# A change to a kernel

A Trainium2 kernel in raw Bass. Each change is traced through the code before it is run; then its result is given, and at the end why.

## The inputs

From the reference program:

~~~python
D_MODEL = 1024
BATCH = 1
SEQ = 256
DEPTH = 2
DEC_BATCH = 8
DEC_SEQ = 4
PAST_LEN = 2048
PAGE_SIZE = 128
N_A_LAYERS = (DEPTH + 1) // 2
N_B_LAYERS = DEPTH // 2
N_VRES = max(N_B_LAYERS - 1, 0)
CHUNK = 128
A_WIDTH = 2 * D_MODEL
A_GROUPS = 8
A_GROUP_DIM = A_WIDTH // A_GROUPS
HEAD_DIM = 64
N_HEADS = D_MODEL // HEAD_DIM
LORA_W = 64
LORA_A = 64
LORA_V = 32
LORA_G = 160
D_FF = 2816
N_EXPERTS = 8
TOP_K = 2
RMS_EPS = 1e-6
LN_EPS = 1e-5
GN_EPS = 64e-5
kernel_name = "gmlp_chunk_rwkv7_hybrid_step"
~~~

The reference program's inputs, by name, type and shape:

~~~text
x_prompt: float32 [1, 256, 1024]
x_sample: float32 [8, 4, 1024]
state_shift: float32 [1, 8, 1024]
state_wkv: float32 [1, 8, 16, 64, 64]
norm_mix_g: float32 [2, 1024]
norm_ffn_g: float32 [2, 1024]
norm_out_g: float32 [1024]
a_w_in: float32 [1, 1024, 4096]
a_b_in: float32 [1, 4096]
a_ln_g: float32 [1, 2048]
a_ln_b: float32 [1, 2048]
a_w_s: float32 [1, 8, 128, 128]
a_b_s: float32 [1, 8, 128]
a_w_out: float32 [1, 2048, 1024]
b_mu: float32 [1, 6, 1024]
b_w_rkv: float32 [1, 3, 1024, 1024]
b_w0: float32 [1, 1024]
b_w1: float32 [1, 1024, 64]
b_w2: float32 [1, 64, 1024]
b_a0: float32 [1, 1024]
b_a1: float32 [1, 1024, 64]
b_a2: float32 [1, 64, 1024]
b_v0: float32 [0, 1024]
b_v1: float32 [0, 1024, 32]
b_v2: float32 [0, 32, 1024]
b_g1: float32 [1, 1024, 160]
b_g2: float32 [1, 160, 1024]
b_k_k: float32 [1, 1024]
b_k_a: float32 [1, 1024]
b_r_k: float32 [1, 16, 64]
b_lnx_g: float32 [1, 1024]
b_lnx_b: float32 [1, 1024]
b_w_out: float32 [1, 1024, 1024]
f_w_gate: float32 [1, 1024, 2816]
f_w_up: float32 [1, 1024, 2816]
f_w_down: float32 [1, 2816, 1024]
m_router: float32 [1, 1024, 8]
m_w_gate: float32 [1, 8, 1024, 2816]
m_w_up: float32 [1, 8, 1024, 2816]
m_w_down: float32 [1, 8, 2816, 1024]
~~~

## The kernel

This version passes the check below. Parts that the changes do not touch are left out, as marked.

~~~python
from contextlib import ExitStack
import concourse.bass as bass
from concourse import mybir
ALU = mybir.AluOpType
ACT = mybir.ActivationFunctionType
AX_X = mybir.AxisListType.X
F32 = mybir.dt.float32
F32R = mybir.dt.float32r
I32 = mybir.dt.int32
U32 = mybir.dt.uint32
P = 128
D, DC = 1024, 8
# ... lines 13 to 15 left out
TILES = ((0, 128), (128, 128), (256, 32))
# ... lines 17 to 21 left out
E_, CAP = 8, 96
# ... lines 23 to 27 left out
RING = 4
# ... lines 29 to 32 left out
EPIECES = 33
ALL = E_ * EPIECES
def trunk_kernel(nc, a, out):
    with ExitStack() as ctx:
# ... lines 37 to 40 left out
        banks = [ctx.enter_context(nc.psum_tensor(f"bank{i}", [P, 512], F32)) for i in range(8)]
# ... lines 42 to 46 left out
        ones = sb("ones", [P, P])
# ... lines 48 to 115 left out
        xtk = sb("xtk", [P, 3, D])
        yS = sb("yS", [P, D])
        sgE = sb("sgE", [P, 512])[0:CAP]
        outg = sb("outg", [P, D])
        hS = sb("hS", [P, 2, 512])[0:CAP]
        Sx = sb("Sx", [P, 3, 2 * CAP])
        Sx0 = sb("Sx0", [P, 3, CAP], F32R)
# ... lines 123 to 183 left out
        X = view(B[0] + 2048, D, "p (h t) -> p h t", h=H)
# ... lines 185 to 214 left out
        def eview(off, n, pattern=None, parts=P, **kw):
            return view(off, n, pattern, parts=parts, mem=emem, **kw)
        tri = eview(0, P)
        slots_i = eview(128, CAP)
        exp_i = eview(224, E_)
        rbase = 256
# ... lines 221 to 223 left out
        top, topi, topf = rt3(1), rt3(2, U32), rt3(3)
        oh1, oh2, chosen, place, wts = rt3(4), rt3(5), rt3(6), rt3(7), rt3(8)
        most = eview(rbase + 300, 2)
        most_i = eview(rbase + 302, 1).bitcast(I32)
        tokid = eview(rbase + 304, 3)
        pk = eview(rbase + 308, 6, "p (i k) -> p i k", i=3)
        pk1, pk2, pk3 = [eview(rbase + 316 + 8 * k, 6, "p (i k) -> p i k", i=3) for k in range(3)]
        ci = eview(rbase + 340, 6, "p (i k) -> p i k", i=3).bitcast(I32)
        ixi = eview(rbase + 348, E_).bitcast(I32)
        ost = eview(rbase + 356, 9, "p (k i) -> p k i", k=3)
        w7 = eview(rbase + 476, 9, "p (k i) -> p k i", k=3)
        ost2 = eview(rbase + 486, 3)
        lnT, rinvT, slot_w = eview(760, 3), eview(764, 3), eview(768, 1, parts=CAP)
# ... lines 237 to 247 stand in the diff
            v_tr v_evac v_aggr std_ready v_rstd v_norm mix_ready mix_done ao_ready ffg_ready ffu_ready
            sg_ready hf_ready fd_ready masks end_tr end_rows shift_out xx_ready mx_ready
            lo1_ready lo1_done lo2_ready lo2_done kvr_ready kvr_done kk_raw kk_sq kn_ready kn_root kk_chain
# ... lines 251 to 253 left out
            gn_root gn_add g_ready yg_ready wo_ready r_const edge_rows r_logit r_chain r_exp r_sel r_pos r_most x0_rows x0_high
            h_tr h_act h_dve e_sx e_ix e_it e_rows e_xtr e_xga e_xgd e_piece e_hi e_lo e_sg e_he e_htr e_hh e_hl e_ya e_yd
            e_yout hrow_out c_chain c_idx c_in c_add o_next o_std chunkv_out y_out q_pe q_act q_dve q_pool exp_ready scaled r_done rows_in
            vec2_in x_sq x_scaled last_sx""".split():
# ... lines 258 to 302 left out
        for n, (loads, _, _) in enumerate(pieces):
# ... lines 304 to 328 left out
        def norm_root(k):
            nc.scalar.wait_ge(S["norm_sum"], k)
            nc.scalar.activation(rt[:, :], banks[6][:, 0:T], ACT.Sqrt, bias=eps[:, 0:1],
                                 scale=1.0 / D).then_inc(S["rms_ready"], 1)
        def norm_act(k, sq):
# ... lines 334 to 336 left out
            nc.scalar.activation(rt[:, :], banks[6][:, 0:T], ACT.Ln, bias=eps[:, 0:1],
                                 scale=1.0 / D).then_inc(S["rms_ready"], 1)
# ... lines 339 to 438 left out
        def main(rd):
            return isinstance(rd, int)
# ... lines 441 to 458 left out
        def _(sp):
# ... lines 460 to 462 left out
            def stream(lo, hi):
                for n in range(lo, hi):
                    if n >= RING:
                        _, name, value = pieces[n - RING]
# ... lines 467 to 474 left out
            sp.dma_start(lnB, a["a_ln_b"].to_broadcast([P, AW])).then_inc(S["rows_in"], 16)
            sp.dma_start(bsB[:, :, 0:P], a["a_b_s"].to_broadcast([P, G, P])).then_inc(S["rows_in"], 16)
# ... lines 477 to 487 left out
            for p in range(DC):
                rows = a["state_wkv"][0, :, 2 * p:2 * p + 2].rearrange("(q x) h i j -> x i q h j", x=2)
                for x in range(2):
                    for h2 in range(2):
                        sp.dma_start(nat[p][64 * x:64 * x + 64, :, h2], rows[x][:, :, h2]).then_inc(S["nat_in"], 16)
            for st in steps:
# ... lines 494 to 499 left out
                if st[0] == "q_st":
                    p = st[1]
                    q_wait(sp, "q_so", p)
                    rows = out["wkv_sample"][0, :, 2 * p:2 * p + 2].rearrange("(q x) h i j -> x i q h j", x=2)
                    for x in range(2):
                        for h2 in range(2):
                            sp.dma_start(rows[x][:, :, h2], nat[p][64 * x:64 * x + 64, :, h2]).then_inc(S["q_out"], 16)
# ... lines 507 to 515 left out
            def e_round(rd):
                for g in range(ALL):
                    if g > EPIECES and g % EPIECES == 12:
                        y_store(rd, g // EPIECES - 1)
                    if main(rd) and g == RING:
                        sp.wait_ge(S["wo_ready"], DC)
                    if main(rd) and g == 18:
                        rows_store()
                    expert_load(sp, rd, g)
                if not main(rd):
# ... lines 526 to 532 stand in the diff
                dst = out["y_sample"].rearrange("b t d -> (b t) d") if i == 2 else out["y_prompt"][0, P * i:P * i + P, :]
                sp.dma_start(dst, ytk[0:n, i, 0, :]).then_inc(S["y_out"], 16)
            e_round(0)
            sp.wait_ge(S["r_most"], 2)
            with sp.If(sp.value_load(most_i[0:1, 0:1], min_val=0, max_val=T) > CAP):
                with sp.Fori(0, 2) as ps:
                    e_round(ps + 1)
                for i in range(3):
                    sp.wait_ge(S["h_dve"], 3 + i + 1)
                    store(i)
            with sp.Else():
# ... lines 544 to 550 stand in the diff
            sp.wait_ge(S["q_out"], 64 * DC)
            sp.wait_ge(S["st_out"], 16)
            sp.wait_ge(S["y_out"], 16 * 3)
        @block.gpsimd
        def _(pool):
            g = nc.gpsimd
            count = [0]
            def step(ins):
                count[0] += 1
                ins.then_inc(S["pool_order"], 1)
                pool.wait_ge(S["pool_order"], count[0])
            step(g.memset(ident[:, :], 0.0))
            g.affine_select(out=ident[:, :], in_=ident[:, :], compare_op=ALU.not_equal, fill=1.0, base=0,
                            pattern=[[-1, P]], channel_multiplier=1).then_inc(S["const"], 1)
            g.memset(ones[:, :], 1.0).then_inc(S["const"], 1)
# ... lines 566 to 642 left out
            for c in range(DC):
                g.tensor_scalar(bonT[:, c, :], bonT[:, c, :], vcol("b_lnx_b", c), None, ALU.add).then_inc(S["gn_add"], 1)
# ... lines 645 to 668 left out
            g.memset(chosen, 0.0).then_inc(S["r_const"], 1)
            g.memset(place, 0.0).then_inc(S["r_const"], 1)
# ... lines 671 to 673 left out
            g.memset(pk, 0.0).then_inc(S["r_const"], 1)
            g.memset(topf, 0.0).then_inc(S["r_const"], 1)
# ... lines 676 to 681 left out
            step(g.memset(yS[0:1, :], 0.0))
            for e in (LAST, E_):
                pool.dma_start(Dy[CAP * e:CAP * e + 1, :], yS[0:1, :]).then_inc(S["edge_rows"], 16)
            pool.dma_start(outg[:, :], a["norm_out_g"].rearrange("(o n) -> o n", o=1).to_broadcast([P, D])) \
                .then_inc(S["edge_rows"], 16)
            for c in range(DC):
                pool.wait_ge(S["r_chain"], c + 1)
                g.tensor_tensor(yT[:, c, :], yT[:, c, :], bonT[:, c, :], ALU.add).then_inc(S["gn_add"], 1)
# ... lines 690 to 705 stand in the diff
                                         in_offset=bass.IndirectOffsetOnAxis(ap=ixi[0:CAP, e:e + 1], axis=0)) \
                        .then_inc(S["e_rows"], 16)
                pool.wait_ge(S["c_idx"], rd + 1)
                if rd:
                    pool.wait_ge(S["e_yout"], rd * 16 * E_ + 16 * LAST)
                    pool.wait_ge(S["e_piece"], rd * ALL + ALL)
                else:
                    pool.wait_ge(S["e_yout"], 16 * LAST)
                    pool.wait_ge(S["e_xtr"], 2 * E_)
                rows = (E_ if rd else LAST) * CAP + 1
                for i, (_, n) in enumerate(TILES):
# ... lines 717 to 726 left out
            pool.wait_ge(S["r_most"], 2)
# ... lines 728 to 732 left out
        def _(act):
# ... lines 734 to 736 left out
            for i, (_, n) in enumerate(TILES):
                if i == 1:
                    act.wait_ge(landed[RING + 1], 16)
                    nc.scalar.activation(xsq[:, 1, :], xtok[:, 1, :], ACT.Square, accum_out=xstat[:, 0, 1:2]).then_inc(S["x_in"], 1)
# ... lines 741 to 743 left out
                nc.scalar.activation(xstat[0:n, 1, i:i + 1], xstat[0:n, 0, i:i + 1], ACT.Sqrt, bias=eps[0:n, 0:1],
                                     scale=1.0 / D).then_inc(S["std_ready"], 1)
# ... lines 746 to 749 left out
            def a_w_high(n):
# ... lines 751 to 754 left out
                nc.scalar.activation(inW[n % 3], a_raw(n), ACT.Copy).then_inc(S["f_hi"], 1)
# ... lines 756 to 898 left out
            for n in range(18):
                act.wait_ge(S["tk_tr"], n + 1)
                m, i, q = n // 6, n % 6 // 2, n % 2
                rows = TILES[i][1]
                dst = Kk[SB, 2] if (m, i) == (1, 2) else tok[0:rows, (0, 2, 1)[m], i]
                s_.activation(dst[:, 512 * q:512 * q + 512], banks[4 + n % 2][0:rows, :], ACT.Copy).then_inc(S["tk_act"], 1)
            for st in steps:
# ... lines 906 to 914 left out
                elif k == "t1":
                    _, i, m = st
# ... lines 917 to 994 left out
            def e_x_high(rd, e):
                for j in range(2):
                    act.wait_ge(S["e_xtr"], rd * 2 * E_ + (2 * e + j + 1))
                    s_.activation(xgH[:, 4 * j:4 * j + 4, CAP * (e % 2):CAP * (e % 2) + CAP],
                                  banks[2 + j][:, 0:4 * CAP].rearrange("p (c s) -> p c s", c=4),
                                  ACT.Copy).then_inc(S["e_xga"], 1)
            def e_result(rd, e):
                act.wait_ge(S["e_piece"], rd * ALL + (e + 1) * EPIECES)
# ... lines 1003 to 1006 left out
                s_.activation(yS[0:CAP, 0:512], banks[4][0:CAP, :], ACT.Copy).then_inc(S["e_ya"], 1)
# ... lines 1008 to 1013 left out
            def row_copy(n):
                act.wait_ge(S["f_xl"], ROW_XL + n + 1)
                i, q = n % 3, n // 3
                rows = TILES[i][1]
                s_.activation(xtk[0:rows, i, 512 * q:512 * q + 512], banks[ROWS_AT[n]][0:rows, :], ACT.Copy) \
                    .then_inc(S["h_act"], 1)
# ... lines 1020 to 1039 left out
            for rows, lo, hi in ((P, 0, 2), (SMP, 2, 3)):
                s_.activation(lnT[0:rows, lo:hi], banks[2][0:rows, lo:hi], ACT.Ln, bias=eps[0:rows, 0:1],
                              scale=1.0 / D).then_inc(S["rms_ready"], 1)
            act.wait_ge(S["rms_ready"], 4)
            for rows, lo, hi in ((P, 0, 2), (SMP, 2, 3)):
                s_.activation(rinvT[0:rows, lo:hi], lnT[0:rows, lo:hi], ACT.Exp, scale=-0.5).then_inc(S["rinv_ready"], 1)
            row_copy(5)
            act.wait_ge(S["r_sel"], 2)
# ... lines 1048 to 1055 stand in the diff
                    e_w_high(rd, 1)
                    e_x_high(rd, 0)
                for g in range(ALL):
                    e, i = g // EPIECES, g % EPIECES
                    if i == 0 and e:
                        e_result(rd, e - 1)
                    if i in SILU_AT:
                        q = SILU_AT.index(i)
                        act.wait_ge(S["e_piece"], rd * ALL + g)
# ... lines 1065 to 1071 stand in the diff
                        act.wait_ge(S["e_htr"], rd * 6 * E_ + (6 * e + q + 1))
                        s_.activation(hH[:, 4 * q:4 * q + nb, :], banks[6 + q % 2][:, 0:nb * CAP]
# ... lines 1074 to 1079 stand in the diff
                    if main(rd) and e == LAST and i == 24:
                        s_.activation(w7[:, 2, 0:1], eps[:, 0:1], ACT.Sqrt)
                        act.wait_ge(S["e_yout"], 16 * LAST)
# ... lines 1083 to 1087 left out
            def last_evict():
                act.wait_ge(S["last_sx"], 6)
                s_.activation(yS[0:CAP, 0:512], banks[4][0:CAP, :], ACT.Copy).then_inc(S["e_ya"], 1)
                act.wait_ge(S["e_piece"], ALL)
                s_.activation(yS[0:CAP, 512:1024], banks[5][0:CAP, :], ACT.Copy).then_inc(S["e_yd"], 1)
            with act.If(act.value_load(most_i[0:1, 0:1], min_val=0, max_val=T) > CAP):
# ... lines 1094 to 1104 left out
            with act.Else():
                act.wait_ge(S["last_sx"], 6)
                s_.activation(yS[0:CAP, 0:512], banks[4][0:CAP, :], ACT.Copy).then_inc(S["e_ya"], 1)
                s_.activation(w7[:, 2, 0:1], eps[:, 0:1], ACT.Sqrt)
                for i, (_, n) in enumerate(TILES):
# ... lines 1110 to 1112 left out
                    if i == 0:
                        act.wait_ge(S["e_piece"], ALL)
                        s_.activation(yS[0:CAP, 512:1024], banks[5][0:CAP, :], ACT.Copy).then_inc(S["e_yd"], 1)
# ... lines 1116 to 1123 left out
                for i in (1, 2):
                    n = TILES[i][1]
                    act.wait_ge(S["r_chain"], r_first + i + 1)
                    act.wait_ge(S["o_next"], 9 + i)
                    s_.activation(ytk[0:n, i, 0, 0:512], ytk[0:n, i, 0, 0:512], ACT.Copy, scale=ost[0:n, 2, i:i + 1]) \
                        .then_inc(S["h_act"], 1)
        @block.vector
        def _(dve):
# ... lines 1132 to 1235 left out
                    v.tensor_tensor(vL[:, c - 1, :], vP[:, c - 1, :], vH[:, c - 1, :].bitcast(F32), ALU.subtract).then_inc(S["f_xl"], 1)
# ... lines 1237 to 1396 left out
            for st in steps:
                k = st[0]
                if k == "score":
                    _, i, g_ = st
# ... lines 1401 to 1413 left out
                elif k == "xl":
                    _, i, m = st
# ... lines 1416 to 1490 left out
            for c in range(DC):
                if c == 6:
                    e_w_low(0, 0)
                dve.wait_ge(S["wo_ready"], c + 1)
                v.tensor_tensor(xT[:, c, :], banks[(c + 4) % 8][:, 0:T], xT[:, c, :], ALU.add).then_inc(S["xt_ready"], 1)
                if c == 5:
                    row_low(0)
                if c == 6:
                    dve.wait_ge(S["edge_rows"], 64)
# ... lines 1500 to 1502 left out
            def step(ins):
                chain[0] += 1
                ins.then_inc(S["r_chain"], 1)
            def steps_done():
                dve.wait_ge(S["r_chain"], chain[0])
            def link(ins):
                step(ins)
                steps_done()
# ... lines 1511 to 1515 left out
            for i, (_, n) in enumerate(TILES):
                step(v.max_index(out=topi[0:n, i, 0:8], in_max=top[0:n, i, 0:8], in_values=banks[4][0:n, 8 * i:8 * i + 8]))
            steps_done()
            link(v.tensor_copy(topf[:, :, 0:2], topi[:, :, 0:2]))
            for k, dst in ((0, oh1), (1, oh2)):
                step(v.tensor_tensor(dst[:, :, 0:8], bc(exp_i, 1, [P, 3, E_]), topf[:, :, k:k + 1].to_broadcast([P, 3, E_]),
                                     ALU.is_equal))
            steps_done()
            v.tensor_tensor(chosen[:, :, 0:8], oh1[:, :, 0:8], oh2[:, :, 0:8], ALU.add).then_inc(S["r_sel"], 1)
            v.tensor_tensor(wts[:, :, 0:1], top[:, :, 1:2], top[:, :, 0:1], ALU.subtract).then_inc(S["r_sel"], 1)
            row_low(3)
            row_low(4)
            dve.wait_ge(S["r_pos"], 1)
            link(v.tensor_copy(place[:, :, 0:8], banks[4][:, 32:56].rearrange("p (i e) -> p i e", i=3)))
            for i, (_, n) in enumerate(TILES):
# ... lines 1531 to 1548 stand in the diff
                    o = CAP * (e % 2)
                    v.tensor_tensor(xgL[:, 4 * j:4 * j + 4, o:o + CAP],
                                    banks[2 + j][:, 0:4 * CAP].rearrange("p (c s) -> p c s", c=4),
                                    xgH[:, 4 * j:4 * j + 4, o:o + CAP].bitcast(F32), ALU.subtract).then_inc(S["e_xgd"], 1)
            def e_result(rd, e):
                dve.wait_ge(S["e_piece"], rd * ALL + (e + 1) * EPIECES)
# ... lines 1555 to 1559 left out
            def c_index(rd):
                base = 0 if main(rd) else rd * 4 + 1
                trash = (LAST if main(rd) else E_) * CAP
                v.tensor_scalar(pk1, pk, 0.0, None, ALU.is_ge).then_inc(S["c_chain"], 1)
# ... lines 1564 to 1566 left out
                v.scalar_tensor_tensor(out=pk3, in0=topf[:, :, 0:2], scalar=float(CAP), in1=pk, op0=ALU.mult,
                                       op1=ALU.add).then_inc(S["c_chain"], 1)
# ... lines 1569 to 1573 left out
                v.scalar_tensor_tensor(out=pk1, in0=pk3, scalar=-float(trash), in1=pk2, op0=ALU.add, op1=ALU.mult) \
                    .then_inc(S["c_chain"], 1)
                dve.wait_ge(S["c_chain"], base + (5 if main(rd) else 4))
                v.tensor_scalar(ci, pk1, float(trash), None, ALU.add).then_inc(S["c_idx"], 1)
            def last_slots():
                for i, (_, n) in enumerate(TILES):
                    for k in range(2):
                        v.scalar_tensor_tensor(out=w7[0:n, k, i:i + 1], in0=topf[0:n, i, k:k + 1], scalar=float(LAST),
                                               in1=wts[0:n, i, 3 + k:4 + k], op0=ALU.is_equal, op1=ALU.mult) \
                            .then_inc(S["o_next"], 1)
                dve.wait_ge(S["o_next"], 6)
                for i, (_, n) in enumerate(TILES):
# ... lines 1586 to 1593 stand in the diff
                dve.wait_ge(S["c_in"], 16 * (j + 1))
                if k:
                    dve.wait_ge(S["c_add"], j)
                v.scalar_tensor_tensor(out=xtk[0:n, i, :], in0=got[j % 3][0:n, :], scalar=wts[0:n, i, 3 + k:4 + k],
                                       in1=xtk[0:n, i, :], op0=ALU.mult, op1=ALU.add).then_inc(S["c_add"], 1)
            def add_last(hf):
                for i in range(3):
                    add_half(hf, i)
            def add_half(hf, i):
                n = TILES[i][1]
                dve.wait_ge(S["last_sx"], (6, 9)[hf] + i + 1)
                v.tensor_tensor(xtk[0:n, i, 512 * hf:512 * hf + 512], banks[(0, 2, 6)[i] + hf][0:n, :],
                                xtk[0:n, i, 512 * hf:512 * hf + 512], ALU.add).then_inc(S["c_add"], 1)
            def last_gain(i):
                n = TILES[i][1]
                dve.wait_ge(S["c_add"], 6 + i + 1)
                v.tensor_tensor(ytk[0:n, i, 0, 0:512], xtk[0:n, i, 0:512], outg[0:n, 0:512], ALU.mult) \
                    .then_inc(S["o_next"], 1)
            def combine(rd):
                for i, (_, n) in enumerate(TILES):
                    for k in range(2):
                        dve.wait_ge(S["c_in"], rd * 96 + 96)
                        if k:
# ... lines 1617 to 1667 stand in the diff
                    if i in MULT_AT:
                        q = MULT_AT.index(i)
                        w = 512 if q < 5 else 256
                        dve.wait_ge(S["e_piece"], rd * ALL + g)
# ... lines 1672 to 1679 stand in the diff
                        dve.wait_ge(S["e_hh"], rd * 6 * E_ + (6 * e + q + 1))
# ... lines 1681 to 1690 stand in the diff
                        if i in ADD_AT:
                            add_got(ADD_AT.index(i))
                    if i == 27 and e < E_ - 1:
# ... lines 1694 to 1700 left out
            assert chain[0] == r_first
            dve.wait_ge(S["edge_rows"], 64)
            with dve.If(dve.value_load(most_i[0:1, 0:1], min_val=0, max_val=T) > CAP):
                add_last(0)
                add_last(1)
                with dve.Fori(0, 2) as ps:
                    dve.wait_ge(S["c_add"], ps * 6 + 12)
                    dve.wait_ge(S["c_in"], ps * 96 + 96)
                    v.tensor_scalar(place, place, float(-CAP), None, ALU.add).then_inc(S["o_next"], 1)
                    v.tensor_scalar(pk, pk, float(-CAP), None, ALU.add).then_inc(S["o_next"], 1)
                    dve.wait_ge(S["o_next"], 2 * ps + 11)
                    e_round(ps + 1)
                for i, (_, n) in enumerate(TILES):
                    dve.wait_ge(S["o_std"], 2 * i + 2)
                    v.reciprocal(ost[0:n, 2, i:i + 1], ost[0:n, 1, i:i + 1]).then_inc(S["r_chain"], 1)
                    dve.wait_ge(S["r_chain"], r_first + i + 1)
                    v.scalar_tensor_tensor(out=ytk[0:n, i, 0, :], in0=xtk[0:n, i, :], scalar=ost[0:n, 2, i:i + 1],
                                           in1=outg[0:n, :], op0=ALU.mult, op1=ALU.mult).then_inc(S["h_dve"], 1)
            with dve.Else():
# ... lines 1720 to 1727 left out
                for i, (_, n) in enumerate(TILES):
# ... lines 1729 to 1732 left out
                    v.scalar_tensor_tensor(out=ytk[0:n, i, 0, lo:D], in0=xtk[0:n, i, lo:D], scalar=ost[0:n, 2, i:i + 1],
                                           in1=outg[0:n, lo:D], op0=ALU.mult, op1=ALU.mult).then_inc(S["h_dve"], 1)
        @block.tensor
        def _(pe):
# ... lines 1737 to 1851 left out
            for n in range(22, FPIECES):
                c, hf = (n - 22) // 2, n % 2
# ... lines 1854 to 1916 left out
            def to_tokens(m):
# ... lines 1918 to 1923 left out
                for n in range(6 * m, 6 * m + 6):
# ... lines 1925 to 1927 left out
                    t0, rows = TILES[i]
# ... lines 1929 to 1994 left out
            for st in steps:
                k = st[0]
                if k == "score":
                    _, i, g_ = st
# ... lines 1999 to 2028 left out
                elif k == "t1":
                    _, i, m = st
# ... lines 2031 to 2040 left out
                elif k == "xl":
                    _, i, m = st
# ... lines 2043 to 2286 left out
                elif k == "wo":
# ... lines 2288 to 2294 left out
                    for c in range(4):
                        mm = t.matmul(banks[4 + c][:, 0:T], wo[c // 2][:, k_, P * (c % 2):P * (c % 2) + P], yT[:, k_, :],
                                      start=(k_ == 0), stop=(k_ == DC - 1))
                        if k_ == DC - 1:
                            mm.then_inc(S["wo_ready"], 1)
# ... lines 2300 to 2305 left out
            def row_transposes(n):
                i, q = n % 3, n // 3
                t0, rows = TILES[i]
# ... lines 2309 to 2313 left out
            for q in range(2, 4):
                w = slot(arrived(), "p (k n) -> p k n", k=DC)
                for j in range(2):
# ... lines 2317 to 2320 left out
                    mm.then_inc(S["wo_ready"], 1)
# ... lines 2322 to 2332 left out
            for i, (_, n) in enumerate(TILES):
                for j in range(i + 1):
                    nj = TILES[j][1]
                    lhs = tri[0:n, 0:n] if j == i else ones[0:nj, 0:n]
                    mm = t.matmul(banks[4][0:n, 32 + 8 * i:40 + 8 * i], lhs, chosen[0:nj, j, 0:8],
                                  start=first, stop=(j == i), skip_group_check=True)
                    first = False
            mm.then_inc(S["r_pos"], 1)
            pe.wait_ge(S["sq_sum"], 3 * (DC - 2))
            pe.wait_ge(S["sq_ready"], 3 * DC)
            for c in (0, DC - 1):
                for i, (t0, n) in enumerate(TILES):
# ... lines 2345 to 2356 stand in the diff
            for hf in range(2):
                for i, (_, n) in enumerate(TILES):
                    if hf == 0:
                        pe.wait_ge(S["e_sx"], i + 1)
                    for name, base, src in (("f_xh", ROW_XH, (xrH, xsH)), ("f_xl", ROW_XL, (xrL, xsL))):
                        pe.wait_ge(S[name], base + 3 * hf + i + 1)
                        rows = src[1][:, :] if i == 2 else src[0][:, i, :]
# ... lines 2364 to 2375 stand in the diff
                else:
                    pe.wait_ge(S["h_act"], 6)
                for c in range(DC):
                    if main(rd) and e == 0 and c % 4 == 0:
                        pe.wait_ge(S["x0_high"], c // 4 + 1)
                    mm = t.transpose(banks[2 + c // 4][:, CAP * (c % 4):CAP * (c % 4) + CAP],
                                     hS[:, c // 4, P * (c % 4):P * (c % 4) + P] if main(rd) and e == 0 else
                                     xrow[:, e % 2, P * c:P * c + P], ident[0:CAP, 0:CAP])
                    if c % 4 == 3:
                        mm.then_inc(S["e_xtr"], 1)
# ... lines 2386 to 2390 left out
            def e_hidden(rd, e, q):
                pe.wait_ge(S["e_he"], rd * 6 * E_ + (6 * e + q + 1))
# ... lines 2393 to 2405 left out
            def last_combine(hf):
                for t_, (t0, n) in enumerate(TILES):
                    t.matmul(banks[(0, 2, 6)[t_] + hf][0:n, :], SwT[:, t0:t0 + n], yS[0:CAP, 512 * hf:512 * hf + 512],
                             start=True, stop=True).then_inc(S["last_sx"], 1)
            def last_down(g):
                if g % EPIECES == 31:
# ... lines 2412 to 2414 left out
                down(g, 1, 0).then_inc(S["last_sx"], 1)
                down(g - 1, 0, 1)
                down(g - 1, 1, 1)
                pe.wait_ge(S["last_sx"], 5)
                pe.wait_ge(S["e_ya"], E_)
                last_combine(0)
                down(g, 0, 1)
# ... lines 2422 to 2433 stand in the diff
                    o = CAP * (e % 2)
                    if main(rd) and g < 2:
# ... lines 2436 to 2438 left out
                    if i in GATE_AT and (not main(rd) or e or i):
                        pe.wait_ge(S["e_sg"], rd * 6 * E_ + (6 * e + GATE_AT.index(i)))
                    if i in UP_AT and (not main(rd) or e or i > 2):
                        pe.wait_ge(S["e_he"], rd * 6 * E_ + (6 * e + UP_AT.index(i)))
# ... lines 2443 to 2454 left out
                    else:
                        r = i - 22
                        pe.wait_ge(S["e_hl"], rd * 6 * E_ + (6 * e + r // 2 + 1))
                        if main(rd) and e == LAST and i >= 31:
# ... lines 2459 to 2462 left out
                        for k in range(2):
                            for hf in range(2):
                                mm = down(g, k, hf)
# ... lines 2466 to 2473 stand in the diff
                        pe.wait_ge(S["last_sx"], 3)
                        for t_, (t0, n) in enumerate(TILES):
                            mm = t.transpose(banks[2][0:CAP, t0:t0 + n], Sx[0:n, t_, 0:CAP], ident[0:n, 0:n])
                        mm.then_inc(S["last_sx"], 1)
# ... lines 2478 to 2481 left out
            pe.wait_ge(S["r_most"], 2)
            with pe.If(pe.value_load(most_i[0:1, 0:1], min_val=0, max_val=T) > CAP):
# ... lines 2484 to 2503 left out
~~~

## The check

Each version is built for the chip and then run in the instruction-level simulator with its race detector on. The run must end, and the outputs must be finite and agree with the reference within bounds. A version can fail by a data race, a semaphore race, a deadlock, NaN or inf, wrong values, a read of memory that it has not written, or a refusal by the build. The simulator fills memory that was never written with NaN and refuses most reads of bytes that still belong to an earlier tile. The race detector takes semaphore waits and drains, with what follows from them, as order. Queue order serves between TensorE's matmuls and transposes, except in the row-tile case below; on another engine it does not order a compute instruction's write after an earlier compute instruction's read, whatever the distance. It also counts as data races, when nothing orders them, two engines on one PSUM bank and 32-partition quadrant, reads included; two matmuls from different row tiles of one tiling mode into one bank and quadrant; and two Pool instructions in which different Q7 cores both read or both write the same 16 partitions, the cores being counted from each operand's start partition. A wait on an engine's compute instruction covers its earlier compute instructions. Most reads of SBUF or PSUM bytes last written under another tensor's name are refused, padding included.

## Change 1, to the kernel above

~~~diff
--- before.py
+++ after.py
@@ -237,11 +237,12 @@
         sq3 = tokens(36096)
         gainB = rows2[:, 0, :]
         hrow = (yS[:, :], rows2[:, 1, :], ytk_rest[:, :])
-        r_first = DC + 3 * 2 + 3 + 1 + 1 + 3 * 5
+        r_first = DC + 3 * 2 + 3 + 1 + 3 * 5
         SwT = view(CHN + 6848, T, parts=CAP)
         got = (rows2[:, 0, :], rows2[:, 1, :], ytk_rest)
         LAST = E_ - 1
         psel = eview(rbase + 368, 48, "p (i k e) -> p i k e", i=3, k=2)
+        tsel = eview(rbase + 416, 48, "p (i k e) -> p i k e", i=3, k=2)
         S = {}
         for name in """const pool_order vec_in x_in wsS_in vec_ready tr_ready xt_ready sq_ready
             norm_sum rms_ready rinv_ready h_ready f_hi f_lo f_xh f_xl bias_lo sq_sum gr_ready ws_tr ws_copied ws_masked z_ready gelu_done
@@ -526,7 +527,7 @@
                     y_store(rd, E_ - 1)
             def rows_store():
                 for i, (t0, n) in enumerate(TILES):
-                    sp.wait_ge(S["h_dve"], i + 1)
+                    sp.wait_ge(S["h_act"], 7 + i)
                     sp.dma_start(Dh[t0:t0 + n, :], hrow[i][0:n, :]).then_inc(S["hrow_out"], 16)
             def store(i):
                 n = TILES[i][1]
@@ -544,7 +545,7 @@
                 for i in range(3):
                     sp.wait_ge(S["h_dve"], 3 + i + 1)
                     if i:
-                        sp.wait_ge(S["h_act"], 6 + i)
+                        sp.wait_ge(S["h_act"], 9 + i)
                     store(i)
             sp.wait_ge(S["chunkv_out"], 16)
             sp.wait_ge(S["shift_out"], 32)
@@ -690,16 +691,22 @@
             q_wait(pool, "q_so", DC - 1)
             pool.dma_start(gainB, a["norm_ffn_g"][1:2, :].to_broadcast([P, D])).then_inc(S["edge_rows"], 16)
             norm_add(3, sq3)
-            pool.wait_ge(S["wo_ready"], DC)
+            pool.wait_ge(S["e_sx"], 3)
             pool.wait_ge(S["e_hi"], 2)
             pool.wait_ge(S["e_lo"], 1)
             g.tensor_tensor(wL[:, hslot(1), :], ering[:, eslot(1), :], wH[:, hslot(1), :].bitcast(F32),
                             ALU.subtract).then_inc(S["e_lo"], 1)
             pool.wait_ge(S["edge_rows"], 64)
+            pool.wait_ge(S["x0_rows"], 2)
+            for i, (_, n) in enumerate(TILES):
+                pool.wait_ge(S["h_act"], 4 + i)
+                g.tensor_tensor(hrow[i][0:n, :], xtk[0:n, i, :], gainB[0:n, :], ALU.mult).then_inc(S["h_dve"], 1)
             pool.wait_ge(S["hrow_out"], 48)
             def e_round(rd):
                 for e in range(0 if rd else 1, E_):
-                    pool.wait_ge(S["e_it"], rd * E_ + e)
+                    pool.wait_ge(S["e_it"], rd + 1)
+                    if rd or e >= 2:
+                        pool.wait_ge(S["e_rows"], rd * 16 * E_ + 16 * (e - 1))
                     if rd or e >= 2:
                         pool.wait_ge(S["e_xtr"], rd * 2 * E_ + 2 * (e - 1))
                     g.indirect_dma_start(out=xrow[:, e % 2, :], out_offset=None, in_=Dh[:, :],
@@ -1048,8 +1055,10 @@
             act.wait_ge(S["rinv_ready"], 4)
             for i, (_, n) in enumerate(TILES):
                 s_.activation(wts[0:n, i, 1:2], wts[0:n, i, 0:1], ACT.Exp, scale=rinvT[0:n, i:i + 1]).then_inc(S["r_exp"], 1)
+            e_x_high(0, 0)
             s_.preload_act_table_set("silu_and_others")
-            e_x_high(0, 0)
+            act.wait_ge(S["r_pos"], 2)
+            s_.activation(slot_w, banks[4][0:CAP, 100:101], ACT.Copy).then_inc(S["r_exp"], 1)
             def e_round(rd):
                 if not main(rd):
                     e_w_high(rd, 0)
@@ -1065,7 +1074,11 @@
                         if not main(rd) or 6 * e + q:
                             act.wait_ge(S["e_he"], rd * 6 * E_ + (6 * e + q))
                         w = 512 if q < 5 else 256
-                        s_.activation(sgE[:, 0:w], banks[0][0:CAP, 0:w], ACT.Silu).then_inc(S["e_sg"], 1)
+                        if main(rd) and e == 0:
+                            act.wait_ge(S["r_exp"], 4)
+                            s_.activation(sgE[:, 0:w], banks[0][0:CAP, 0:w], ACT.Silu, scale=slot_w).then_inc(S["e_sg"], 1)
+                        else:
+                            s_.activation(sgE[:, 0:w], banks[0][0:CAP, 0:w], ACT.Silu).then_inc(S["e_sg"], 1)
                     if i in HID_AT:
                         q = HID_AT.index(i)
                         nb = 4 if q < 5 else 2
@@ -1074,6 +1087,11 @@
                                       .rearrange("p (j s) -> p j s", j=nb), ACT.Copy).then_inc(S["e_hh"], 1)
                     if i == 27 and e < E_ - 1:
                         e_x_high(rd, e + 1)
+                    if main(rd) and g in (4, 5, 6):
+                        n = TILES[g - 4][1]
+                        act.wait_ge(S["h_dve"], g - 3)
+                        s_.activation(hrow[g - 4][0:n, :], hrow[g - 4][0:n, :], ACT.Copy, scale=rinvT[0:n, g - 4:g - 3]) \
+                            .then_inc(S["h_act"], 1)
                     if main(rd) and e == LAST and i == 10:
                         act.wait_ge(S["last_sx"], 4)
                         s_.activation(SwT, banks[2][0:CAP, 0:T], ACT.Copy).then_inc(S["last_sx"], 1)
@@ -1531,18 +1549,29 @@
                 v.tensor_scalar(Sx0[0:n, i, :], slots_i[0:n, :], place[0:n, i, 0:1], chosen[0:n, i, 0:1],
                                 ALU.is_equal, ALU.mult).then_inc(S["e_sx"], 1)
             row_low(5)
-            def e_slots(rd, e):
-                if main(rd) and e == 2:
-                    dve.wait_ge(S["e_xtr"], 2)
-                elif not main(rd) or e > 2:
-                    dve.wait_ge(S["e_ix"], rd * E_ + (e - 2))
-                o = CAP * (e % 2)
-                for i, (_, n) in enumerate(TILES):
-                    v.tensor_scalar(Sx[0:n, i, o:o + CAP], slots_i[0:n, :], place[0:n, i, e:e + 1],
-                                    chosen[0:n, i, e:e + 1], ALU.is_equal, ALU.mult).then_inc(S["e_sx"], 1)
-            def e_index(rd, e):
-                dve.wait_ge(S["e_ix"], rd * E_ + e)
-                v.tensor_copy(ixi[0:CAP, e:e + 1], banks[3][0:CAP, 500:501]).then_inc(S["e_it"], 1)
+            def choice_tokens(i):
+                n = TILES[i][1]
+                for k in range(2):
+                    v.scalar_tensor_tensor(out=tsel[0:n, i, k, :], in0=exp_i[0:n, :], scalar=topf[0:n, i, k:k + 1],
+                                           in1=tokid[0:n, i:i + 1].to_broadcast([n, E_]), op0=ALU.is_equal,
+                                           op1=ALU.mult).then_inc(S["e_sx"], 1)
+            def choice_place(i):
+                n = TILES[i][1]
+                for k in range(2):
+                    step(v.scalar_tensor_tensor(out=psel[0:n, i, k, :], in0=exp_i[0:n, :], scalar=topf[0:n, i, k:k + 1],
+                                                in1=place[0:n, i, 0:8], op0=ALU.is_equal, op1=ALU.mult,
+                                                accum_out=pk[0:n, i, k:k + 1]))
+                choice_tokens(i)
+            def choice_slots(tiles):
+                steps_done()
+                for i in tiles:
+                    n = TILES[i][1]
+                    for k in range(2):
+                        v.tensor_scalar(Sx[0:n, i, CAP * k:CAP * k + CAP], slots_i[0:n, :], pk[0:n, i, k:k + 1], None,
+                                        ALU.is_equal).then_inc(S["e_sx"], 1)
+            def e_index(rd):
+                dve.wait_ge(S["e_ix"], rd + 1)
+                v.tensor_copy(ixi[0:CAP, :], banks[3][0:CAP, 500:500 + E_]).then_inc(S["e_it"], 1)
             def e_x_low(rd, e):
                 for j in range(2):
                     dve.wait_ge(S["e_xga"], rd * 2 * E_ + (2 * e + j + 1))
@@ -1586,8 +1615,8 @@
                     v.tensor_tensor(w7[0:n, 2, i:i + 1], w7[0:n, 0, i:i + 1], w7[0:n, 1, i:i + 1], ALU.add).then_inc(S["o_next"], 1)
                 dve.wait_ge(S["o_next"], 9)
                 for i, (_, n) in enumerate(TILES):
-                    v.tensor_scalar(Sx[0:n, i, 0:CAP], Sx[0:n, i, CAP:2 * CAP], w7[0:n, 2, i:i + 1], None, ALU.mult) \
-                        .then_inc(S["last_sx"], 1)
+                    v.tensor_scalar(Sx[0:n, i, 0:CAP], slots_i[0:n, :], place[0:n, i, LAST:LAST + 1], w7[0:n, 2, i:i + 1],
+                                    ALU.is_equal, ALU.mult).then_inc(S["last_sx"], 1)
             def add_got(j):
                 i, k = j // 2, j % 2
                 n = TILES[i][1]
@@ -1617,51 +1646,47 @@
                             dve.wait_ge(S["c_add"], rd * 6 + 6 + (2 * i + 1))
                         v.scalar_tensor_tensor(out=xtk[0:n, i, :], in0=ytk[0:n, i, k, :], scalar=wts[0:n, i, 3 + k:4 + k],
                                                in1=xtk[0:n, i, :], op0=ALU.mult, op1=ALU.add).then_inc(S["c_add"], 1)
-            def weights_chain():
+            def weights_chain(stage):
+                dve.wait_ge(S["r_exp"], 4)
                 for i, (_, n) in enumerate(TILES):
-                    dve.wait_ge(S["r_exp"], 3)
-                    link(v.tensor_scalar(wts[0:n, i, 2:3], wts[0:n, i, 1:2], 1.0, None, ALU.add))
-                    link(v.reciprocal(wts[0:n, i, 3:4], wts[0:n, i, 2:3]))
-                    link(v.tensor_tensor(wts[0:n, i, 4:5], wts[0:n, i, 1:2], wts[0:n, i, 3:4], ALU.mult))
-                    for k in range(2):
-                        link(v.scalar_tensor_tensor(out=psel[0:n, i, k, :], in0=exp_i[0:n, :], scalar=topf[0:n, i, k:k + 1],
-                                                    in1=place[0:n, i, 0:8], op0=ALU.is_equal, op1=ALU.mult,
-                                                    accum_out=pk[0:n, i, k:k + 1]))
-            def token_row(i):
-                n = TILES[i][1]
-                dve.wait_ge(S["h_act"], 6)
-                dve.wait_ge(S["edge_rows"], 64)
-                v.scalar_tensor_tensor(out=hrow[i][0:n, :], in0=xtk[0:n, i, :], scalar=rinvT[0:n, i:i + 1],
-                                       in1=gainB[0:n, :], op0=ALU.mult, op1=ALU.mult).then_inc(S["h_dve"], 1)
-            dve.wait_ge(S["r_pos"], 2)
-            link(v.tensor_copy(slot_w, banks[2][0:CAP, 16:17]))
+                    if stage == 0:
+                        step(v.tensor_scalar(wts[0:n, i, 2:3], wts[0:n, i, 1:2], 1.0, None, ALU.add))
+                    elif stage == 1:
+                        step(v.reciprocal(wts[0:n, i, 3:4], wts[0:n, i, 2:3]))
+                    else:
+                        step(v.tensor_tensor(wts[0:n, i, 4:5], wts[0:n, i, 1:2], wts[0:n, i, 3:4], ALU.mult))
+                steps_done()
             for hf in range(2):
                 dve.wait_ge(S["x0_rows"], hf + 1)
-                v.scalar_tensor_tensor(out=hS[:, hf, :], in0=banks[6 + hf][0:CAP, :], scalar=slot_w,
-                                       in1=gainB[0:CAP, 512 * hf:512 * hf + 512], op0=ALU.mult, op1=ALU.mult) \
-                    .then_inc(S["x0_high"], 1)
+                v.tensor_tensor(hS[:, hf, :], banks[6 + hf][0:CAP, :],
+                                gainB[0:CAP, 512 * hf:512 * hf + 512], ALU.mult).then_inc(S["x0_high"], 1)
             e_x_low(0, 0)
-            dve.wait_ge(S["r_pos"], 3)
-            v.reduce_max(most[:, 0:1], banks[5][:, 64:72], AX_X).then_inc(S["r_most"], 1)
-            dve.wait_ge(S["r_most"], 1)
-            v.tensor_copy(most_i, most[:, 0:1]).then_inc(S["r_most"], 1)
             dve.wait_ge(S["e_lo"], 2)
             e_w_low(0, 2)
             def e_round(rd):
                 if not main(rd):
-                    e_slots(rd, 0)
-                    e_index(rd, 0)
+                    choice_slots(range(3))
+                    e_index(rd)
                     e_w_low(rd, 0)
                     e_w_low(rd, 1)
                     e_x_low(rd, 0)
                     c_index(rd)
                 for g in range(ALL):
                     e, i = g // EPIECES, g % EPIECES
-                    if main(rd) and g in (3, 5, 7):
-                        token_row((g - 3) // 2)
-                    if main(rd) and g == 10:
-                        weights_chain()
-                    if main(rd) and g == 12:
+                    if main(rd) and g == 3:
+                        dve.wait_ge(S["r_pos"], 3)
+                        v.reduce_max(most[:, 0:1], banks[5][:, 64:72], AX_X).then_inc(S["r_most"], 1)
+                        dve.wait_ge(S["r_most"], 1)
+                        v.tensor_copy(most_i, most[:, 0:1]).then_inc(S["r_most"], 1)
+                    if main(rd) and g in (5, 6, 7):
+                        choice_place(g - 5)
+                    if main(rd) and g in (8, 9, 10):
+                        choice_slots((g - 8,))
+                    if main(rd) and g == 14:
+                        e_index(rd)
+                    if main(rd) and EPIECES + 5 <= g < EPIECES + 8:
+                        weights_chain(g - EPIECES - 5)
+                    if main(rd) and g == EPIECES + 12:
                         c_index(rd)
                     if i == 0 and e:
                         e_result(rd, e - 1)
@@ -1672,8 +1697,13 @@
                         dve.wait_ge(S["e_sg"], rd * 6 * E_ + (6 * e + q + 1))
                         if not main(rd) or 6 * e + q >= 2:
                             dve.wait_ge(S["e_htr"], rd * 6 * E_ + (6 * e + q - 1))
-                        v.tensor_tensor(hS[:, q % 2, 0:w], banks[1][0:CAP, 0:w], sgE[:, 0:w], ALU.mult) \
-                            .then_inc(S["e_he"], 1)
+                        if main(rd) and e == 0:
+                            dve.wait_ge(S["r_exp"], 4)
+                            v.scalar_tensor_tensor(out=hS[:, q % 2, 0:w], in0=banks[1][0:CAP, 0:w], scalar=slot_w,
+                                                   in1=sgE[:, 0:w], op0=ALU.mult, op1=ALU.mult).then_inc(S["e_he"], 1)
+                        else:
+                            v.tensor_tensor(hS[:, q % 2, 0:w], banks[1][0:CAP, 0:w], sgE[:, 0:w], ALU.mult) \
+                                .then_inc(S["e_he"], 1)
                     if i in HID_AT:
                         q = HID_AT.index(i)
                         nb = 4 if q < 5 else 2
@@ -1681,10 +1711,6 @@
                         v.tensor_tensor(hL[:, 4 * q:4 * q + nb, :], banks[6 + q % 2][:, 0:nb * CAP]
                                         .rearrange("p (j s) -> p j s", j=nb), hH[:, 4 * q:4 * q + nb, :].bitcast(F32),
                                         ALU.subtract).then_inc(S["e_hl"], 1)
-                    if i == 5 and e < E_ - 1:
-                        e_slots(rd, e + 1)
-                    if i == 9 and e < E_ - 1:
-                        e_index(rd, e + 1)
                     if main(rd) and e == LAST:
                         if i == 5:
                             last_slots()
@@ -2345,12 +2371,12 @@
                     mm = t.matmul(banks[2][0:n, i:i + 1], sq3[:, c, t0:t0 + n], ones[:, 0:1],
                                   start=(c == 0 and i == 0), stop=(c > 0), skip_group_check=True)
             mm.then_inc(S["norm_sum"], 1)
-            def e_index(rd, e):
-                pe.wait_ge(S["e_sx"], rd * 3 * E_ + 3 * (e + 1))
-                o = CAP * (e % 2)
+            def e_index(rd):
+                pe.wait_ge(S["e_sx"], rd * 6 + 15)
                 for i, (_, rows) in enumerate(TILES):
-                    mm = t.matmul(banks[3][0:CAP, 500:501], Sx[0:rows, i, o:o + CAP], tokid[0:rows, i:i + 1],
-                                  start=(i == 0), stop=(i == 2))
+                    for k in range(2):
+                        mm = t.matmul(banks[3][0:CAP, 500:500 + E_], Sx[0:rows, i, CAP * k:CAP * k + CAP], tsel[0:rows, i, k, :],
+                                      start=(i == 0 and k == 0), stop=(i == 2 and k == 1))
                 mm.then_inc(S["e_ix"], 1)
             pe.wait_ge(S["h_act"], 3)
             pe.wait_ge(S["f_xl"], ROW_XL + 3)
@@ -2364,12 +2390,6 @@
                         mm = t.matmul(banks[6 + hf][0:CAP, :], Sx0[0:n, i, :], rows[:, 512 * hf:512 * hf + 512],
                                       start=(i == 0 and name == "f_xh"), stop=(i == 2 and name == "f_xl"))
                 mm.then_inc(S["x0_rows"], 1)
-                if hf == 0:
-                    pe.wait_ge(S["rinv_ready"], 4)
-                    for i, (_, n) in enumerate(TILES):
-                        mm = t.matmul(banks[2][0:CAP, 16:17], Sx0[0:n, i, :].bitcast(F32), rinvT[0:n, i:i + 1],
-                                      start=(i == 0), stop=(i == 2))
-                    mm.then_inc(S["r_pos"], 1)
             def e_tokens(rd, e):
                 if not main(rd) or e:
                     pe.wait_ge(S["e_rows"], rd * 16 * E_ + 16 * e)
@@ -2422,12 +2442,13 @@
                 return down(g, 1, 1)
             def e_round(rd):
                 if not main(rd):
-                    e_index(rd, 0)
+                    e_index(rd)
                 e_tokens(rd, 0)
                 if main(rd):
-                    for j in range(3):
-                        nj = TILES[j][1]
-                        mm = t.matmul(banks[5][:, 64:72], ones[0:nj, :], chosen[0:nj, j, 0:8], start=(j == 0), stop=(j == 2))
+                    pe.wait_ge(S["rinv_ready"], 4)
+                    for i, (_, n) in enumerate(TILES):
+                        mm = t.matmul(banks[4][0:CAP, 100:101], Sx0[0:n, i, :].bitcast(F32), rinvT[0:n, i:i + 1],
+                                      start=(i == 0), stop=(i == 2))
                     mm.then_inc(S["r_pos"], 1)
                 for g in range(ALL):
                     e, i = g // EPIECES, g % EPIECES
@@ -2466,8 +2487,13 @@
                     mm.then_inc(S["e_piece"], 1)
                     if i in TRANSPOSE_AT:
                         e_hidden(rd, e, TRANSPOSE_AT.index(i))
-                    if i == 6 and e < E_ - 1:
-                        e_index(rd, e + 1)
+                    if main(rd) and g == 2:
+                        for j in range(3):
+                            nj = TILES[j][1]
+                            mm = t.matmul(banks[5][:, 64:72], ones[0:nj, :], chosen[0:nj, j, 0:8], start=(j == 0), stop=(j == 2))
+                        mm.then_inc(S["r_pos"], 1)
+                    if main(rd) and g == 12:
+                        e_index(rd)
                     if i == 25 and e < E_ - 1:
                         e_tokens(rd, e + 1)
                     if main(rd) and e == LAST and i == 8:
~~~

### Trace

1. Hunks in order.
 - `r_first` drops one term; `tsel` is added at rbase+416, 48 wide.
 - SP `rows_store` waits `h_act` 7+i; the final store waits `h_act` 9+i.
 - Pool waits `e_sx` 3 instead of `wo_ready`, computes `hrow` from `xtk`*`gainB` (`h_dve`), and gathers on `e_it` rd+1 plus an `e_rows` wait.
 - ACT copies `slot_w` from bank 4 column 100 (`r_exp` 4), uses it as the Silu scale in expert 0, and scales `hrow` at g=4,5,6.
 - DVE gets `choice_place`, `choice_tokens`, `choice_slots`, one `e_index` per round, staged `weights_chain`, a moved `most`, and a new `last_slots` source.
 - PE does one index matmul group into bank 3 500:508; the slot_w matmul moves to bank 4, the counts to after g=2.

2. Does the chain still meet `assert chain[0] == r_first`? The slot_w `link` is removed (-1). The old per-tile five are now 2 steps in `choice_place` and 3 in `weights_chain`: 3*5=15. The constant fell by one, so it agrees.

3. Space of `tsel`: psel covers rbase+368..416, tsel 416..464, and w7 starts at 476. It is a view of the same `emem`. Rows 0:n are written by `choice_tokens` and PE reads `tsel[0:rows, ...]`, so there is no unwritten read. DVE newly reads `tokid`, which is set up in unprinted lines. If Pool builds it with the other constants, `dve.wait_ge(S["edge_rows"], 64)` at c==6 comes after Pool's awaited `step(g.memset(yS...))` and covers it.

4. `e_sx` counts: Sx0 gives 3, choice_tokens 6 (9), choice_slots 6 (15). PE waits rd*6+15 = 15; round 1 adds 6 for 21, round 2 gives 27. `e_ix` and `e_it` rise once a round, matching rd+1. The x0 matmuls' wait `i + 1` is met by the Sx0 writes alone.

5. Index values: Sx is (slot == pk) per choice k and tsel is (expert == choice)*token. The sum over 3 tiles and 2 choices gives the token in slot s of expert e; empty slots give 0, as before. `pk` is an accumulator result and `choice_slots` opens with `steps_done()`, closing read-after-write. Later rounds subtract CAP from pk and wait `o_next` before `choice_slots`. `psel` is written at distinct k.

6. Is there a cycle at g=12? PE after piece 12 waits `e_sx` 15, issued at the head of DVE's g=10. DVE's multiplications up to g=10 need at most `e_piece` 10. DVE g=14 then waits `e_ix` 1, which PE gives after piece 12. The look-ahead of `e_w_low` is in unprinted lines. Counts: PE issues them after piece 2 and DVE waits `r_pos` 3 at g=3, with `e_w_low(0, 2)` done before the loop.

7. Does bank 3 collide? PE's index write at g=12 follows gate matmuls that consumed xgH and xgL, hence after the bank 2/3 reads. DVE reads 500:508 at g=14; the next PE write is `e_tokens(0,1)` at g=25, which waits `e_rows` 16, reached only by the gather behind `e_it` 1. In round 1, PE's write waits `e_sx` 21, which DVE reaches after `add_last`; this covers the bank 3 reads there.

8. The removed PE block held `pe.wait_ge(S["rinv_ready"], 4)` before bank 2 was rewritten. Can the `e_tokens(0,0)` transposes now meet ACT's Ln reads of bank 2? `e_tokens` still waits `h_act` 6. `row_copy(5)` gives the sixth and stands after the Ln and Exp lines on ACT, so that completion covers the Ln reads.

9. Bank 4 column 100: earlier readers include DVE's max_index and `place` copy, before the `x0_high` that PE awaited, and any row copies, under `h_act` 6. ACT reads after `r_pos` 2. The first `down` write at i=22 waits `e_hl` 1, behind DVE's `r_exp` 4 wait in the mult. `first_mm` clears a bank's bits and not its data, as the Trainium skill's PSUM page says; no open group remains in bank 4. Bank 5: the DVE reduce at g=3 precedes `e_hl` in the same way.

10. slot_w algebra: x0 is now unscaled; gate gets `scale=slot_w` inside Silu and up gets the scalar. Both are linear in the row's inverse norm, so the value is unchanged. Only `main(rd) and e == 0` takes it; other experts gather scaled rows. `r_exp` reaches 3 from the Exps and 4 from the copy, all on ACT, and both consumers wait for 4. ACT may read PSUM and write SBUF; operands start at partition 0.

11. `hrow` on Pool: tile i needs row copies n=i and 3+i, done at `h_act` 4+i. gainB is covered by `edge_rows` 64, which also covers the DMA reading yS[0:1]. Operands are in SBUF and start at partition 0, so Q7 cores stay on their own partitions. ACT waits `h_dve` 1..3 at g=4..6 and raises `h_act` to 7..9; SP waits 7+i. ACT's tail raises 10 and 11, met by `9 + i`. Could the Pool write come too early for `ytk_rest`, whose overlay is not printed? The `x0_rows` 2 wait keeps PE's row reads ahead of it, and DVE's row_low as well; what else lies there is unseen.

12. Mixed `h_dve` increments: the DVE final three need c_add and c_in, which come after Pool's gathers, after `hrow_out` 48 and so after ACT's three waits. No wait of 1..3 can be met by DVE's increments.

13. Gathers: e=1 waits `e_it` 1; e=2 adds `e_rows` 16 and `e_xtr` 2; e=7 needs `e_rows` 96 and `e_xtr` 12. Main ends at 112, and rd=1 e=0 waits 128-16=112. PE's `rd * 16 * E_ + 16 * e` is 128 after that gather. Column 0 of ixi is unused in main. `ixi` is rewritten in round 1 only after DVE's `c_in` wait, behind the gathers on Pool.

14. Pool's dropped `wo_ready` wait: `e_sx` 3 comes from DVE after its `wo_ready` c+1 waits to DC, so it is implied. hS overwritten by the first mult: `e_x_low(0,0)` waits `e_xga`, which follows `e_xtr`, so the transposes have read it.

15. `last_slots`: Sx is rebuilt from slots_i == place times w7; w7 is zero for tokens that did not choose the last expert, so unmasked place does no harm. PE's earlier Sx reads are closed by `e_ix` 1. `weights_chain` at g=38..40 precedes `c_index` at 45 and the later uses of wts.

16. No fault was found on the printed lines. The riskiest access is PE's bank 2 rewrite after losing its `rinv_ready` wait, closed by `pe.wait_ge(S["h_act"], 6)`; next is Pool's earlier write of `ytk_rest`, held by `x0_rows` 2. The forecast is a pass, with doubt left for unseen overlays.

Verdict before the run: it passes the check (chance of passing: 77 in 100).

### Result

The version passed the check. It also gave the right result on a Trainium2 chip.

## Why change 1 passed

A near version failed with a data race:

~~~text
RaceCondition: Single-core race (core 0)
WRITE(yS) without proper synchronization with prior op READ(xsL) which is PE instruction #5632, but this WRITE is only synchronized with PE instructions through #5620.
Prior Instruction I-16617 :  PE Matmult wait:S[f_xl]>=73 out=[dt.float32@bank6_set:[[512, 96], [1, 512]]] in=[dt.float32r@xsL_set:[[1024, 32], [1, 512]], dt.float32r@Sx0_set+192:[[288, 32], [1, 96]]] start_tensor_calc=False stop_tensor_calc=True tile_size=(32, 128) tile_position=(0, 0)  update:S[x0_rows]++1
[cut]
~~~

From that version to this one:

~~~diff
--- before.py
+++ after.py
@@ -698,4 +698,5 @@
                             ALU.subtract).then_inc(S["e_lo"], 1)
             pool.wait_ge(S["edge_rows"], 64)
+            pool.wait_ge(S["x0_rows"], 2)
             for i, (_, n) in enumerate(TILES):
                 pool.wait_ge(S["h_act"], 4 + i)
~~~

The change moves the building of `hrow` from DVE to Pool. In the old kernel `token_row` was called on DVE after the loop with `dve.wait_ge(S["x0_rows"], hf + 1)`, so its writes followed both x0 matmul groups.

On Pool, `h_act` 4+i orders the write only after ACT's row copies, which wait on `f_xl` and say nothing of PE's x0 matmuls. `e_sx` 3 comes from DVE's Sx0 writes, which those matmuls consume. `edge_rows` 64 concerns DMAs. The line that orders PE's reads is `pool.wait_ge(S["x0_rows"], 2)`, raised by the last matmul of each group.

The near version lacks exactly that line. Its message names a WRITE(yS), where `hrow[0]` is `yS[:, :]`, against PE instruction #5632 reading `xsL` into bank 6, with synchronization only through #5620. That matmul itself raises `x0_rows`. So xsL shares bytes with yS; the overlay is not printed, but the message shows it. Waiting for 2 also covers the second half's reads of the x0 rows.

The deciding rule is the check's: the race detector takes semaphore waits and drains, with what follows from them, as order, and a wait on an engine's compute instruction covers its earlier compute instructions. That is consistent with the Trainium skill's overview, by which engines run in parallel and synchronize only through semaphores.

The trace in hindsight. The forecast was right. Step 11 decided it: it cites `x0_rows` 2 as keeping "PE's row reads ahead of it". 

It aimed that wait at `ytk_rest`, with the overlay admitted as unseen; the message names `yS`, that is `hrow[0]`. Step 16 ranked the bank 2 rewrite above it, though the near run shows that this wait is needed and tests nothing of bank 2. The recounts hold: `r_first`, `e_sx` 15, 21 and 27, `e_rows` 112 and 128, `h_act` 4+i. The result settles the doubt over unseen overlays for the schedule that ran. Step 3 on `tokid` and step 6 on `e_w_low` rested on left-out lines.

To carry over. When a write moves to another engine, list the waits that stood before it on the old engine, and check that the new queue also waits for the readers of every tensor sharing those bytes; a wait on the producers of its inputs need not cover them.
